# Reordered first layer norm and hi/lo split feeding the first query tiles, and a new matmul order in the wide up-projection

A Trainium2 kernel in raw Bass, reviewed for correctness before it was run.

## The reference

~~~python
import jax, jax.numpy as jnp
from jax import lax
import numpy as np
D_MODEL = 2048
BATCH = 1
SEQ = 256
DEPTH = 1
D_MIX = D_MODEL
D_CONF = D_MIX // 2
D_SC = D_MIX - D_CONF
CONF_KERNEL = 31
SC_KERNEL = 3
D_IN_PROJ = 2 * D_CONF + 3 * D_SC
PEER_HEADS = 8
N_KEYS = 128
N_EXPERTS = N_KEYS * N_KEYS
D_KEY = 256
D_HALF = D_KEY // 2
TOPK_HALF = 16
TOPK = 16
TOKEN_BLOCK = 128
LN_EPS = 1e-5
DEEPNORM_ALPHA = (2.0 * DEPTH) ** 0.25
DEEPNORM_BETA = (8.0 * DEPTH) ** -0.25
kernel_name = 'hybrid_conformer_shortconv_peer_layer'
def layer_norm(x, g, b):
    xf = x.astype(jnp.float32)
    mu = jnp.mean(xf, axis=-1, keepdims=True)
    var = jnp.mean(jnp.square(xf - mu), axis=-1, keepdims=True)
    y = (xf - mu) * lax.rsqrt(var + LN_EPS) * g.astype(jnp.float32) + b.astype(jnp.float32)
    return y.astype(x.dtype)
def causal_depthwise_conv(x, w, b):
    k, c = w.shape
    y = lax.conv_general_dilated(
        x, w[:, None, :].astype(x.dtype), window_strides=(1,), padding=[(k - 1, 0)],
        dimension_numbers=('NWC', 'WIO', 'NWC'), feature_group_count=c)
    return y + b
def peer_block(x_tok, w_q, sub_keys, peer_u, peer_v):
    t = x_tok.shape[0]
    q = (x_tok @ w_q).reshape(t, PEER_HEADS, 2, D_HALF)
    s = jnp.einsum('thpc,hpnc->thpn', q, sub_keys).astype(jnp.float32)
    s1, i1 = lax.top_k(s[:, :, 0], TOPK_HALF)
    s2, i2 = lax.top_k(s[:, :, 1], TOPK_HALF)
    cand = (s1[..., :, None] + s2[..., None, :]).reshape(t, PEER_HEADS, TOPK_HALF * TOPK_HALF)
    top_s, ci = lax.top_k(cand, TOPK)
    e1 = jnp.take_along_axis(i1, ci // TOPK_HALF, axis=-1)
    e2 = jnp.take_along_axis(i2, ci % TOPK_HALF, axis=-1)
    experts = e1 * N_KEYS + e2
    g = jax.nn.softmax(top_s, axis=-1)
    u_sel = peer_u[experts]
    act = jax.nn.gelu(jnp.einsum('td,thkd->thk', x_tok, u_sel), approximate=False)
    coef = act * g.astype(act.dtype)
    v_sel = peer_v[experts]
    return jnp.einsum('thk,thkd->td', coef, v_sel)
def setup_inputs(seed: int = 0) -> dict:
    key = jax.random.key(seed)
    ks = jax.random.split(key, 20)
    f32 = jnp.float32
    L = DEPTH
    def nrm(k, shape, scale):
        return jax.random.normal(k, shape, f32) * scale
    return {
        'x': jax.random.normal(ks[0], (BATCH, SEQ, D_MODEL), f32),
        'w_in': nrm(ks[1], (L, D_MODEL, D_IN_PROJ), D_MODEL ** -0.5),
        'b_in': nrm(ks[2], (L, D_IN_PROJ), 0.02),
        'conf_conv_w': nrm(ks[3], (L, CONF_KERNEL, D_CONF), CONF_KERNEL ** -0.5),
        'conf_conv_b': nrm(ks[4], (L, D_CONF), 0.02),
        'conf_ln_g': 1.0 + nrm(ks[5], (L, D_CONF), 0.02),
        'conf_ln_b': nrm(ks[6], (L, D_CONF), 0.02),
        'sc_conv_w': nrm(ks[7], (L, SC_KERNEL, D_SC), SC_KERNEL ** -0.5),
        'sc_conv_b': nrm(ks[8], (L, D_SC), 0.02),
        'w_out': nrm(ks[9], (L, D_MIX, D_MODEL), D_MIX ** -0.5 * DEEPNORM_BETA),
        'b_out': nrm(ks[10], (L, D_MODEL), 0.02),
        'ln1_g': 1.0 + nrm(ks[11], (L, D_MODEL), 0.02),
        'ln1_b': nrm(ks[12], (L, D_MODEL), 0.02),
        'w_q': nrm(ks[13], (L, D_MODEL, PEER_HEADS * D_KEY), D_MODEL ** -0.5),
        'sub_keys': nrm(ks[14], (L, PEER_HEADS, 2, N_KEYS, D_HALF), D_HALF ** -0.5),
        'peer_u': nrm(ks[15], (L, N_EXPERTS, D_MODEL), D_MODEL ** -0.5),
        'peer_v': nrm(ks[16], (L, N_EXPERTS, D_MODEL), DEEPNORM_BETA),
        'ln2_g': 1.0 + nrm(ks[17], (L, D_MODEL), 0.02),
        'ln2_b': nrm(ks[18], (L, D_MODEL), 0.02),
    }
def reference(x, w_in, b_in, conf_conv_w, conf_conv_b, conf_ln_g, conf_ln_b,
              sc_conv_w, sc_conv_b, w_out, b_out, ln1_g, ln1_b,
              w_q, sub_keys, peer_u, peer_v, ln2_g, ln2_b):
    splits = [D_CONF, 2 * D_CONF, 2 * D_CONF + D_SC, 2 * D_CONF + 2 * D_SC]
    for l in range(DEPTH):
        h = x @ w_in[l] + b_in[l]
        a_val, a_gate, sc_b, sc_c, sc_h = jnp.split(h, splits, axis=-1)
        a = a_val * jax.nn.sigmoid(a_gate)
        a = causal_depthwise_conv(a, conf_conv_w[l], conf_conv_b[l])
        a = jax.nn.silu(layer_norm(a, conf_ln_g[l], conf_ln_b[l]))
        s = sc_b * causal_depthwise_conv(sc_c * sc_h, sc_conv_w[l], sc_conv_b[l])
        y = jnp.concatenate([a, s], axis=-1) @ w_out[l] + b_out[l]
        x = layer_norm(DEEPNORM_ALPHA * x + y, ln1_g[l], ln1_b[l])
        x_blocks = x.reshape(-1, TOKEN_BLOCK, D_MODEL)
        wq_l, sk_l, u_l, v_l = w_q[l], sub_keys[l], peer_u[l], peer_v[l]
        f = lax.map(lambda xb: peer_block(xb, wq_l, sk_l, u_l, v_l), x_blocks)
        f = f.reshape(x.shape)
        x = layer_norm(DEEPNORM_ALPHA * x + f, ln2_g[l], ln2_b[l])
    return x
_drawn_inputs = setup_inputs
def setup_inputs(seed=0):
    import zlib
    import numpy as np
    out = dict(_drawn_inputs(seed))
    spreads = {}
    factors = {'conf_ln_g': 2.901, 'conf_ln_b': 3.508, 'sc_conv_b': 2.734, 'ln2_g': 2.826, 'ln2_b': 2.842}
    for name, (base, spread) in spreads.items():
        noise = np.random.default_rng([zlib.crc32(name.encode()), seed]).standard_normal(out[name].shape)
        drawn = base * np.exp(spread * noise) if base else spread * noise
        out[name] = __import__('jax').numpy.asarray(drawn.astype(out[name].dtype))
    for name, factor in factors.items():
        out[name] = (out[name] * factor).astype(out[name].dtype)
    return out
~~~

## The kernel before

This version passed the check below.

Parts that the change does not touch are left out, as marked.

~~~python
import concourse.bass as bass
from concourse import mybir
from contextlib import ExitStack
P = 128
T = 256
TB = T // P
D = 2048
KT = D // P
HALF = KT // 2
CONF_TILES = 8
SC_TILES = 8
TAPS = 31
SC_TAPS = 3
HEADS = 8
TOPK = 16
N_KEYS = 128
DCH = 512
NCH = D // DCH
GROUP = 4
GROUPS = N_KEYS // GROUP
BATCH = 8
INNER = 2
OUTER = BATCH // INNER
JOINED = 2
JCOLS = JOINED * DCH
NB = T // BATCH
PICKS = HEADS * TOPK
ROWS = 4
PICKS_IN = 8
PART_OF_TILE = 2
DUMP_ENDS = [16, 32, 48, 64, 80, 96, 112, 120, 124, 127, N_KEYS]
DUMPS = len(DUMP_ENDS)
PARTS = 2
LOWER = 2.0 ** 11
EXPONENT = 0x7F800000
FRACTION = 0x007FFFFF
ONE = 0x3F800000
ALPHA = 2.0 ** 0.25
EPS = 1e-5
RAW = 4
SPLIT = 4
LEAD = 3
HLEAD = LEAD + 1
U_CONF = 0
U_SC = U_CONF + 2 * 2 * CONF_TILES
U_OUT = U_SC + 3 * 2 * SC_TILES
U_Q = U_OUT + NCH * HALF
U_UP = U_Q + 2 * 2 * HEADS
U_DOWN = U_UP + 2 * N_KEYS
U_END = U_DOWN + 2 * NCH * GROUPS
EXP_AT = 5
SEL_AT = 14
U_ROUTED = U_UP + 36
GATE0 = 18
WIDE0 = GATE0
GATE_STEP = 3
COEF0_AT = 122
X1_BACK_AT, PIECE_STEP = 72, 16
DUMP_TILES = [115, 116, 117, 118, 119, 120, 121, 123, 126, 127]
LAST = 4
ORDER = [0, 2, 1, 3]
G_LAST = GROUPS - LAST
G_EARLY = 18
U_LAST = U_DOWN + 2 * NCH * G_LAST
def gate_tile(m):
    return GATE0 + GATE_STEP * m
def gated_tokens(c):
    return BATCH * len([m for m in range(NB) if gate_tile(m) <= c])
def coef_slot(g):
    return g % 2 if g <= G_LAST else 1 + g - G_LAST
def down_unit(g, j):
    if g < G_LAST:
        return U_DOWN + 2 * NCH * g + 2 * ORDER.index(j)
    return U_LAST + 2 * LAST * ORDER.index(j) + 2 * (g - G_LAST)
DOWN_ORDER = [(g, j, h) for g in range(G_LAST) for j in ORDER for h in range(2)] + \
    [(g, j, h) for j in ORDER for g in range(G_LAST, GROUPS) for h in range(2)]
def blocks_of(j):
    return [0] if j < JOINED else [0, 1]
X1_ORDER = [(0, 0), (0, 1), (0, 2), (1, 0), (1, 1), (0, 3), (1, 2), (1, 3)]
X1_HALF = 5
LN2_VECTOR = [(1, 0), (1, 1), (0, 0), (0, 1), (0, 2)]
LN2_POOL = [(1, 2), (1, 3), (0, 3)]
RAW_LATE = 3
RING = RAW + RAW_LATE
U_DEEP = U_DOWN + RAW
def raw_slot(u):
    return (u - U_DEEP) % RING if isinstance(u, int) and u >= U_DEEP else u % RAW
def raw_loads(u):
    before = U_DEEP // RAW if raw_slot(u) < RAW else 0
    return before + (u - U_DEEP) // RING + 1
def raw_before(u):
    if u < U_DEEP:
        return u - RAW
    if u - RING >= U_DEEP:
        return u - RING
    return u - RAW if raw_slot(u) < RAW else None
FIRST = {U_CONF, U_CONF + 1}
UNSPLIT = FIRST | {U_DOWN + 2 * NCH * g + 5 for g in range(4, G_LAST, 2)}
V_UNITS = 2 * JOINED * GROUPS
PICK0 = 13
COPY0, COPY1 = 24, U_DOWN - 8
def unsplit(u):
    return isinstance(u, int) and u in UNSPLIT
def pick_unit(k):
# ... lines 105 to 108 left out
PC_B = 0
PC_CW = PC_B + 2 * CONF_TILES + 3 * SC_TILES
PC_CB = PC_CW + CONF_TILES * TAPS
PC_LG = PC_CB + CONF_TILES
PC_LB = PC_LG + CONF_TILES
PC_SW = PC_LB + CONF_TILES
PC_SB = PC_SW + SC_TILES * SC_TAPS
PC_END = PC_SB + SC_TILES
def build(nc, x_t, x_nat, w_in, w_out, w_q, u_w, v_w, params, sub_keys, b_out, ln1_g, ln1_b, ln2_g, ln2_b, out):
# ... lines 118 to 122 left out
    ALU = mybir.AluOpType
    ACT = mybir.ActivationFunctionType
    AX = mybir.AxisListType
    ds = bass.ds
    ctx = ExitStack()
    with ctx:
        def sb(name, shape, dt, where=ctx):
            return where.enter_context(nc.sbuf_tensor(name, shape, dt))
        def sem(name):
            return ctx.enter_context(nc.semaphore(name))
# ... lines 133 to 161 left out
        xt = sb("xt", [P, KT, 2, T], f32r)
        xt_hi, xt_lo = xt[:, :, 0, :], xt[:, :, 1, :]
        sb("early_pad", [P, 56], f32)
        early = ExitStack()
# ... lines 166 to 229 left out
        x1_dram = nc.dram_tensor("x1_spill", [TB, P, D], f32, kind="Internal").ap()
        hid_dram = nc.dram_tensor("hid_spill", [P * N_KEYS * P, 1], f32, kind="Internal").ap()
        hid_tiles = hid_dram.rearrange("(p c t) o -> p c (t o)", c=N_KEYS, p=P, t=P)
        v_rows = nc.dram_tensor("v_rows", [N_KEYS * N_KEYS, JOINED * DCH], f32, kind="Internal").ap()
        v_rows_of = v_rows.rearrange("(p g e) (j c) -> p g e j c", p=P, e=2, c=DCH)
        psum = ctx.enter_context(nc.psum_tensor("psum", [P, 8, DCH], f32))
# ... lines 236 to 265 left out
        xhi_done = sem("xhi_done")
        xlo_done = sem("xlo_done")
        pool_done = sem("pool_done")
        iota_done = sem("iota_done")
# ... lines 270 to 295 left out
        x1_tr = sem("x1_tr")
        x1hi_done = sem("x1hi_done")
        x1lo_done = sem("x1lo_done")
        x1_out = sem("x1_out")
        res_in = sem("res_in")
# ... lines 301 to 350 left out
        PER_HEAD = 2 * 10 + 2 + 10
# ... lines 352 to 357 left out
        def _(sp):
# ... lines 359 to 410 left out
            for n, (g, j, h) in enumerate(DOWN_ORDER):
# ... lines 412 to 416 left out
                if at == 0 and 0 <= i < TB * NCH:
                    sl = slice(i % NCH * DCH, (i % NCH + 1) * DCH)
                    sp.dma_start(res[:, i // NCH, sl], x1_dram[i // NCH, :, sl]).then_inc(res_in, 16)
                load(U_DOWN + n, v_w[2 * NCH * g + 2 * j + h])
            sp.wait_ge(clo_done, 9)
            for i in range(2 * NCH):
                sl = slice(i // 2 * DCH, (i // 2 + 1) * DCH)
                dst, src = ((ln2g, ln2_g), (ln2b, ln2_b))[i % 2]
                sp.dma_start(dst[:, sl], src[:, sl].to_broadcast([P, DCH])).then_inc(ln2_in, 16)
            for n, (b, d) in enumerate(LN2_VECTOR):
                sp.wait_ge(fin, n + 1)
# ... lines 428 to 431 left out
        def _(pool):
            nc.gpsimd.iota(iota[:, :], [[1, P]], base=0, channel_multiplier=0,
                           allow_small_or_imprecise_dtypes=True).then_inc(iota_done, 1)
            pool.wait_ge(iota_done, 1)
            nc.gpsimd.tensor_copy(iota_t[:, :, :], iota[:, :].unsqueeze(2).to_broadcast([P, P, INNER]))\
# ... lines 437 to 441 left out
            nc.gpsimd.iota(sp_tok[:, :], [[1, 1]], base=0, channel_multiplier=1,
                           allow_small_or_imprecise_dtypes=True).then_inc(tok_done, 1)
            pool.wait_ge(pool_done, 4)
            nc.gpsimd.affine_select(out=ident[:, :], in_=ident[:, :], compare_op=ALU.not_equal, fill=1.0,
# ... lines 446 to 481 left out
            for n, (b, d) in enumerate(LN2_POOL):
                sl = slice(d * DCH, (d + 1) * DCH)
                pool.wait_ge(normed, 2 * n + 2)
                nc.gpsimd.tensor_tensor(res[:, b, sl], res[:, b, sl], ln2g[:, sl], ALU.mult).then_inc(pool_ln, 1)
                pool.wait_ge(pool_ln, n + 1)
                nc.gpsimd.tensor_tensor(res[:, b, sl], res[:, b, sl], ln2b[:, sl], ALU.add).then_inc(fin_pool, 1)
        @block.scalar
        def _(act):
# ... lines 490 to 506 left out
            def x_hi(c):
                act.wait_ge(xt_in[c], 16)
                nc.scalar.activation(xt_hi[:, 4 * c:4 * c + 4, :], xt_raw[:, 4 * c:4 * c + 4, :],
                                     ACT.Copy).then_inc(xhi_done, 1)
            act.dma_start(prm[:, :], params).then_inc(prm_in, 16)
# ... lines 512 to 518 left out
            with act.Fori(0, CONF_TILES // 2) as i:
                for b in range(2):
                    u = U_CONF + 8 * i + 4 * b
                    t = 2 * i + b
                    for s in range(3):
                        hi(u + HLEAD + s, U_CONF + 4 * b + HLEAD + s)
                    act.wait_ge(used, USED0 + u + 4)
                    act.wait_ge(glu_done, GLU0 + t - 1)
                    nc.scalar.activation(sig[:, b, :], bank[2 + b][:, 0:T], ACT.Sigmoid,
                                         bias=prm[:, ds(PC_B + 2 * t + 1, 1)]).then_inc(sig_done, 1)
                    hi(u + HLEAD + 3, U_CONF + 4 * b + HLEAD + 3)
            for s in range(2):
                hi(U_SC + HLEAD + s, U_SC + HLEAD + s)
# ... lines 532 to 572 left out
            nc.scalar.activation(rstd[:, 1, :], mv[:, 1, 1:2], ACT.Sqrt).then_inc(ln_std, 1)
            for n, (b, d) in enumerate(X1_ORDER):
                act.wait_ge(x1_tr, n + 1)
                nc.scalar.activation(xt_hi[:, 4 * d:4 * d + 4, b * P:(b + 1) * P],
                                     x1_bank(b, d)[:, :].rearrange("p (k t) -> p k t", t=P), ACT.Copy)\
                    .then_inc(x1hi_done, 1)
            def scores_out(t):
                act.wait_ge(s_ready, t + 1)
                nc.scalar.activation(s_all[:, t, :], bank[6 + t % 2][:, 0:T], ACT.Copy).then_inc(s_copied, 1)
            for t in range(2 * HEADS):
                u = U_Q + 2 * t
                hi(u + HLEAD, u + HLEAD)
                if t:
# ... lines 586 to 640 left out
            for c in range(N_KEYS):
# ... lines 642 to 657 left out
                if c in DUMP_TILES:
                    dump(DUMP_TILES.index(c))
                if c == COEF0_AT:
                    coef_hi(0)
            for u in range(U_DOWN, U_END):
                if u + HLEAD < U_END and not unsplit(u + HLEAD):
                    hi(u + HLEAD, u + HLEAD)
                if u in coef_at:
# ... lines 666 to 689 left out
        def _(dve):
# ... lines 691 to 693 left out
            def lo(u, slot_u):
                if vector_takes(slot_u):
                    dve.wait_ge(hi_done, u + 1)
                    hi_w, lo_w = parts_of(slot_u)
                    tt(lo_w[:, :], raw_of(slot_u), hi_w[:, :].bitcast(f32),
                       ALU.subtract).then_inc(lo_done[slot_u % SPLIT], lo_step(u))
            def lo_step(u):
# ... lines 701 to 707 left out
            def x_lo(c):
                dve.wait_ge(xhi_done, c + 1)
                tt(xt_lo[:, 4 * c:4 * c + 4, :], xt_raw[:, 4 * c:4 * c + 4, :],
                   xt_hi[:, 4 * c:4 * c + 4, :].bitcast(f32), ALU.subtract).then_inc(xlo_done, 1)
            x_lo(0)
            x_lo(1)
# ... lines 714 to 738 left out
                return x2_place(b, d)
            def columns(x, b, d):
                return x[:, b, d * DCH:(d + 1) * DCH]
            def add_chunk(b, d):
                return link(tt(x1_in(b, d), x1_in(b, d), columns(acc, b, d), ALU.add))
            def chunk_stats(b, d, added, x_in):
                dve.wait_ge(ln_chain, added)
                return link(nc.vector.bn_stats(stats[:, b, d, :], x_in(b, d)))
            def moments(b):
                dve.wait_ge(ln_chain, chain[0])
                dve.wait_ge(ln_chain, link(nc.vector.bn_aggr(mv[:, b, :],
                                                             stats[:, b, :, :].rearrange("p c s -> p (c s)"))))
                nc.vector.tensor_scalar_add(mv[:, b, 1:2], mv[:, b, 1:2], EPS).then_inc(ln_var, 1)
            def inverse(b, count):
                dve.wait_ge(ln_std, count)
                return link(nc.vector.reciprocal(rstd[:, b, :], rstd[:, b, :]))
            def centre(b, d, g, x_in):
                return link(stt(x_in(b, d), x_in(b, d), mv[:, b, 0:1], g[:, d * DCH:(d + 1) * DCH],
                                ALU.subtract, ALU.mult))
            def scale(b, d, b_, needs, done, x_in, x_out):
                dve.wait_ge(ln_chain, needs)
                stt(columns(x_out, b, d), x_in(b, d), rstd[:, b, :], b_[:, d * DCH:(d + 1) * DCH],
                    ALU.mult, ALU.add).then_inc(done, 1)
            def x1_lo(n):
                b, d = X1_ORDER[n]
                dve.wait_ge(x1hi_done, n + 1)
                tt(xt_lo[:, 4 * d:4 * d + 4, b * P:(b + 1) * P], x1_bank(b, d)[:, :].rearrange("p (k t) -> p k t", t=P),
                   xt_hi[:, 4 * d:4 * d + 4, b * P:(b + 1) * P].bitcast(f32), ALU.subtract).then_inc(x1lo_done, 1)
            H1 = 14
            stream_lo(U_CONF + LEAD, 4)
            with dve.Fori(0, CONF_TILES // 2) as i:
                for b in range(2):
                    u = U_CONF + 8 * i + 4 * (b + 1) + LEAD
                    t = 2 * i + b
                    dve.wait_ge(sig_done, t + 1)
                    stt(apad[:, ds(t, 1), TAPS - 1:TAPS - 1 + T].rearrange("p a t -> p (a t)"), bank[b][:, 0:T],
                        prm[:, ds(PC_B + 2 * t, 1)], sig[:, b, :], ALU.add, ALU.mult).then_inc(glu_done, 1)
                    dve.wait_ge(glu_done, GLU0 + t + 1)
                    for s in range(4):
                        for k in range(H1 * s // 4, H1 * (s + 1) // 4):
                            tap(t, k, H1 * t + max(k - 1, 0))
                        lo(u + s, U_CONF + 4 * (b + 1) + LEAD + s)
            dve.wait_ge(xn_in, 16)
            dve.wait_ge(bo_in, 16)
            for b in range(TB):
                stt(acc[:, b, :], acc[:, b, :], ALPHA, bo[:, :], ALU.mult, ALU.add).then_inc(xres_done, 1)
                stream_lo(U_SC + LEAD + 4 + b, 1)
            T1 = H1 * CONF_TILES
            H2 = TAPS - H1
            LO_AT = (1, 4, 7, 10, 13, H2 - 1)
            MIX_AT = 9
            with dve.Fori(0, SC_TILES // 4) as i:
                for b in range(4):
# ... lines 792 to 808 left out
                    for k in range(H2):
# ... lines 810 to 814 left out
                        if k in LO_AT:
                            s = LO_AT.index(k)
                            lo(u + s, U_SC + 6 * (b + 1) + LEAD + s)
                        if k == MIX_AT:
# ... lines 819 to 847 left out
            for h in range(2):
                sl = slice(4 * h, 4 * h + 4)
                tt(cacc[:, 0, sl, :], cacc[:, 0, sl, :], lnt[:, 0, :].unsqueeze(1).to_broadcast([P, 4, T]),
                   ALU.mult).then_inc(cnorm_done, 1)
            stream_lo(o + 13, 1)
# ... lines 853 to 859 left out
            for d in range(NCH - 1):
                stream_lo(lo_next, o + 21 + 4 * d - lo_next)
                lo_next = o + 21 + 4 * d
                dve.wait_ge(used, USED0 + U_OUT + 4 * (NCH + d + 1))
                added = [add_chunk(b, d) for b in range(TB)]
                for b in range(TB):
                    chunk_stats(b, d, added[b], x1_in)
            stream_lo(lo_next, U_Q + LEAD - lo_next)
            def centre1(b, d):
                return centre(b, d, ln_g, x1_in)
            def scale1(b, d, needs):
                scale(b, d, ln_b, needs, x1_done, x1_in, acc)
            d = NCH - 1
            dve.wait_ge(y0_done, 1)
            chunk_stats(0, d, add_chunk(0, d), x1_in)
            moments(0)
            dve.wait_ge(ln1_in, 32)
            c00 = centre1(0, 0)
            inverse(0, 1)
            c01 = centre1(0, 1)
            scale1(0, 0, c01 - 1)
            c02 = centre1(0, 2)
            scale1(0, 1, c01)
            scale1(0, 2, c02)
            dve.wait_ge(used, USED0 + U_Q)
            chunk_stats(1, d, add_chunk(1, d), x1_in)
            moments(1)
            c10 = centre1(1, 0)
            inverse(1, 2)
            c11 = centre1(1, 1)
            scale1(1, 0, c11 - 1)
            c03 = centre1(0, 3)
            scale1(1, 1, c11)
            for n in range(X1_HALF):
                x1_lo(n)
            c12 = centre1(1, 2)
            scale1(0, 3, c03)
            c13 = centre1(1, 3)
            scale1(1, 2, c12)
            scale1(1, 3, c13)
            for n in range(X1_HALF, TB * NCH):
                x1_lo(n)
            NEG = -3.0e38
            def top16(src, rest, v, idx, first):
                steps = [
                    lambda b: nc.vector.max(v(b, 0), src(b)),
                    lambda b: nc.vector.max_index(idx(b, 0), v(b, 0), src(b)),
                    lambda b: nc.vector.match_replace(rest(b), v(b, 0), src(b), NEG),
                    lambda b: nc.vector.max(v(b, 1), rest(b)),
                    lambda b: nc.vector.max_index(idx(b, 1), v(b, 1), rest(b)),
                ]
                needs = [None, 0, 0, 2, 3]
                for n, step in enumerate(steps):
                    for b in range(TB):
                        if needs[n] is not None:
                            dve.wait_ge(rt, first + 2 * needs[n] + b + 1)
                            dve.nop(nofuse=True)
                        step(b).then_inc(rt, 1)
            for t in range(2 * HEADS):
                h, two = t // 2, t % 2
                r0 = PER_HEAD * h + 10 * two
                dve.wait_ge(s_copied, t + 1)
                dve.nop(nofuse=True)
                top16(lambda b: s_all[:, t, b * P:(b + 1) * P],
                      lambda b: srest[:, b, :],
                      lambda b, e: hv[two][:, b, 8 * e:8 * e + 8],
                      lambda b, e: hidx[:, b, t, 8 * e:8 * e + 8], r0)
                if two:
                    r1 = PER_HEAD * h + 20
# ... lines 929 to 933 left out
                    dve.wait_ge(rt, r1 + 2)
                    dve.nop(nofuse=True)
                    top16(lambda b: cand[:, b, :, :].rearrange("p a k -> p (a k)"),
                          lambda b: crest[:, b, :],
                          lambda b, e: tv[:, b, h, 8 * e:8 * e + 8],
                          lambda b, e: tci[:, b, h, 8 * e:8 * e + 8], r1 + 2)
            R = [PER_HEAD * HEADS]
            def link_rt(ins):
# ... lines 942 to 1049 left out
            def gates_in(m):
                e = gate_tile(m)
                sl = slice(BATCH * m, BATCH * (m + 1))
                dve.wait_ge(g_copied, 2 * m + 2)
                stt(hid[:, e:N_KEYS, sl], gate_part(1, e, N_KEYS), 1.0 / LOWER, hid[:, e:N_KEYS, sl],
                    ALU.mult, ALU.add).then_inc(g_added, 1)
                stt(gtmp[:, 0:e, :], gate_part(1, 0, e), 1.0 / LOWER, gtmp[:, 0:e, :],
                    ALU.mult, ALU.add).then_inc(g_added, 1)
                dve.wait_ge(g_added, 2 * m + 2)
                dve.wait_ge(gelu_done, PART_OF_TILE * e)
                tt(hid[:, 0:e, sl], hid[:, 0:e, sl], gtmp[:, 0:e, :], ALU.mult).then_inc(g_folded, 1)
            def add_halves(c):
                dve.wait_ge(used, USED0 + U_UP + 2 * c + 2)
                both = bank[c % 2]
                nc.vector.tensor_reduce(bank[6 + c % 2][:, T:2 * T], both.rearrange("p (a t) -> p t a", a=2), AX.X,
                                        ALU.add).then_inc(halves_added, 1)
            def gate_tile_of(c):
# ... lines 1067 to 1078 left out
            def pick_coefs(n):
                sl = slice(PICKS_IN * n, PICKS_IN * (n + 1))
                dve.wait_ge(act_in[n], 16 * PICKS_IN)
                tt(sp_coef[:, sl], sp_coef[:, sl], sp_once[:, sl], ALU.mult).then_inc(coef_done, 1)
            def pick(k):
                if k % PICKS_IN == 0:
# ... lines 1085 to 1122 left out
            for u in range(U_DOWN, U_END):
                if u + LEAD < U_END and not unsplit(u + LEAD):
                    lo(u + LEAD, u + LEAD)
                if u == U_DOWN:
# ... lines 1127 to 1153 left out
            dve.wait_ge(ln2_in, 16 * 2 * NCH)
            c10 = centre2(1, 0)
            inverse(1, TB + 1)
            rstd_out()
            c11 = centre2(1, 1)
            scale2(1, 0, c10 + 1)
            scale2(1, 1, c11)
            dve.wait_ge(used, USED0 + U_END)
            chunk_stats(0, d, add_down(0, d), x2_in)
            moments(0)
            c00 = centre2(0, 0)
            inverse(0, TB + 2)
            rstd_out()
            c01 = centre2(0, 1)
            scale2(0, 0, c00 + 1)
            c02 = centre2(0, 2)
            scale2(0, 1, c01)
            scale2(0, 2, c02)
        @block.tensor
        def _(pe):
            mm = nc.tensor.matmul
            def stationary_unit(u, slot_u, half, dst, x_ready=None):
                wait_lo(pe, u, slot_u)
                hi_w, lo_w = w_hi[slot_u % SPLIT], w_lo[slot_u % SPLIT]
                for k in range(HALF):
                    kk = HALF * half + k
                    if x_ready and k % 4 == 0:
                        pe.wait_ge(x_ready, kk // 4 + 1)
                    sl = slice(k * P, (k + 1) * P)
                    st, en = half == 0 and k == 0, half == 1 and k == HALF - 1
                    mm(dst, hi_w[:, sl], xt_hi[:, kk, :], start=st, stop=False)
                    mm(dst, hi_w[:, sl], xt_lo[:, kk, :], start=False, stop=False)
                    i = mm(dst, lo_w[:, sl], xt_hi[:, kk, :], start=False, stop=en)
                i.then_inc(used, 1)
            def wide_unit(u, slot_u, half, both):
                wait_lo(pe, u, slot_u)
                hi_w, lo_w = w_hi[slot_u % SPLIT], w_lo[slot_u % SPLIT]
                for k in range(HALF):
                    kk = HALF * half + k
                    sl = slice(k * P, (k + 1) * P)
                    st, en = half == 0 and k == 0, half == 1 and k == HALF - 1
                    x_both = xt[:, kk, :, :].rearrange("p a t -> p (a t)")
                    if not en:
                        mm(both, hi_w[:, sl], x_both, start=st, stop=False)
                    i = mm(both[:, 0:T], lo_w[:, sl], xt_hi[:, kk, :], start=False, stop=False)
                    if en:
                        i = mm(both, hi_w[:, sl], x_both, start=False, stop=True)
                i.then_inc(used, 1)
            pe.wait_ge(pool_done, 5)
            for _ in range(28):
                nc.tensor.transpose(bank[7][:, 0:P], ident[:, :], ident[:, :])
            def first_unit(u, half, dst):
                pe.wait_ge(raw_in[raw_slot(u)], 16)
                for k in range(HALF):
                    kk = HALF * half + k
                    if k % 4 == 0:
                        pe.wait_ge(xt_in[kk // 4], 16)
                    i = mm(dst, raw_of(u)[:, k * P:(k + 1) * P], xt_raw[:, kk, :],
                           start=kk == 0, stop=kk == KT - 1)
                i.then_inc(used, 1)
            def conf_tiles(i):
                for b in range(2):
                    t = 2 * i + b
                    pe.wait_ge(glu_done, GLU0 + t - 1)
                    for w in range(2):
                        for h in range(2):
                            n = 4 * b + 2 * w + h
                            if isinstance(i, int) and U_CONF + n in FIRST:
                                first_unit(U_CONF + n, h, bank[0][:, 0:T])
                            else:
                                stationary_unit(U_CONF + 8 * i + n, U_CONF + n, h, bank[2 * w + b][:, 0:T], xlo_done)
            conf_tiles(0)
            with pe.Fori(1, CONF_TILES // 2) as i:
                conf_tiles(i)
            with pe.Fori(0, SC_TILES // 4) as i:
                for b in range(4):
                    t = 4 * i + b
                    if b < 2:
                        pe.wait_ge(glu_done, GLU0 + CONF_TILES - 1 + b)
                    pe.wait_ge(s_done, S0 + t - 1)
                    for w in range(3):
                        for h in range(2):
                            n = 6 * b + 2 * w + h
                            stationary_unit(U_SC + 24 * i + n, U_SC + n, h, bank[2 * w + b % 2][:, 0:T])
            def out_units(u0, k0, d, first, last):
                whole = not (last and d == NCH - 1)
                for n, blocks in [(n, [0, 1]) for n in range(4)] if whole else [(n, [b]) for b in (0, 1) for n in range(4)]:
                    wait_lo(pe, u0 + n, u0 + n)
                    hi_w, lo_w = w_hi[(u0 + n) % SPLIT], w_lo[(u0 + n) % SPLIT]
                    for k in range(2):
                        kk = k0 + 2 * n + k
                        if u0 < U_OUT + 4:
                            pe.wait_ge(s_done, S0 + kk - CONF_TILES + 1)
                        if u0 == U_OUT + 4 * NCH and k == 0:
                            pe.wait_ge(a_lo_done, n // 2 + 1)
                        st, en = first and n == 0 and k == 0, last and n == 3 and k == 1
                        w1, w2 = hi_w[:, k * DCH:(k + 1) * DCH], lo_w[:, k * DCH:(k + 1) * DCH]
                        for b in blocks:
                            a1, a2 = mix_hi[:, kk, b * P:(b + 1) * P], mix_lo[:, kk, b * P:(b + 1) * P]
                            dst = y_banks[d][b][:, :]
                            mm(dst, a1, w1, start=st, stop=False)
                            mm(dst, a1, w2, start=False, stop=False)
                            i = mm(dst, a2, w1, start=False, stop=en)
                    if 1 in blocks:
                        i.then_inc(used, 1)
                    elif n == 3:
                        i.then_inc(y0_done, 1)
            for d in range(2):
                out_units(U_OUT + 4 * d, CONF_TILES, d, True, False)
            pe.wait_ge(csum_done, 3)
            mm(bank[0][:, 0:T], ones[:, :], cacc[:, 1, 0, :], start=True, stop=True).then_inc(mean_done, 1)
            out_units(U_OUT + 8, CONF_TILES, 2, True, False)
            pe.wait_ge(sqsum_done, 3)
            mm(bank[2][:, 0:T], ones[:, :], cacc[:, 1, 0, :], start=True, stop=True).then_inc(var_done, 1)
            pe.wait_ge(veps_done, 1)
            out_units(U_OUT + 12, CONF_TILES, 3, True, False)
            for d in range(NCH):
                out_units(U_OUT + 16 + 4 * d, 0, d, False, True)
            pe.wait_ge(pool_done, 5)
            def transpose_x1(n):
                b, d = X1_ORDER[n]
                pe.wait_ge(x1_done, n + 1)
                for k in range(4):
                    i = nc.tensor.transpose(x1_bank(b, d)[:, k * P:(k + 1) * P],
                                            acc[:, b, d * DCH + k * P:d * DCH + (k + 1) * P], ident[:, :])
                i.then_inc(x1_tr, 1)
            for n in range(X1_HALF):
                transpose_x1(n)
            pe.wait_ge(keys_in, 16)
            def scores(t):
                pe.wait_ge(qt_done, t + 1)
                if t >= 2:
                    pe.wait_ge(s_copied, t - 1)
                for b in range(TB):
                    i = mm(bank[6 + t % 2][:, b * P:(b + 1) * P], q_t[t % 2][:, b * P:(b + 1) * P],
                           keys[:, N_KEYS * t:N_KEYS * (t + 1)], start=True, stop=True)
                i.then_inc(s_ready, 1)
            def up_half(c, h, c_ring, wide=False):
                u = U_UP + 2 * c + h
                if h == 0 and not (isinstance(c, int) and c < 2):
                    pe.wait_ge(gelu_done, PART_OF_TILE * (c - 1))
                if wide:
                    wide_unit(u, U_UP + 2 * c_ring + h, h, bank[c_ring % 2])
                else:
                    stationary_unit(u, U_UP + 2 * c_ring + h, h, bank[c_ring % 2][:, 0:T])
            pe.wait_ge(x1lo_done, X1_HALF)
            stationary_unit(U_Q, U_Q, 0, bank[4][:, 0:T])
            for n in range(X1_HALF, TB * NCH):
                transpose_x1(n)
            stationary_unit(U_Q + 1, U_Q + 1, 0, bank[5][:, 0:T])
            pe.wait_ge(x1lo_done, 8)
            for t in range(2):
                stationary_unit(U_Q + 2 + t, U_Q + 2 + t, 1, bank[4 + t][:, 0:T])
            scores(0)
            for t in range(2, 2 * HEADS):
                u = U_Q + 2 * t
                pe.wait_ge(qt_done, t - 1)
                stationary_unit(u, u, 0, bank[4 + t % 2][:, 0:T])
                scores(t - 1)
                stationary_unit(u + 1, u + 1, 1, bank[4 + t % 2][:, 0:T])
            pe.wait_ge(qt_done, 2 * HEADS - 1)
            up_half(0, 0, 0)
            scores(2 * HEADS - 1)
            up_half(0, 1, 0)
            pe.wait_ge(qt_done, 2 * HEADS)
            def up(c, c_ring, between=None, wide=False):
                up_half(c, 0, c_ring, wide)
                if between:
                    between()
                up_half(c, 1, c_ring, wide)
            def transpose_selections():
# ... lines 1325 to 1331 left out
            def gate_batch(m):
                pe.wait_ge(oh1_done, m + 1)
                pe.wait_ge(oh2_done, PARTS * m + PARTS)
                if not (isinstance(m, int) and m == 0):
                    pe.wait_ge(g_added, 2 * m)
                for t in range(BATCH):
                    i = mm(bank[2 + t // 2][:, (t % 2) * PARTS * N_KEYS:(t % 2 + 1) * PARTS * N_KEYS], oh1[:, t // INNER, :, t % INNER],
                           oh2g[:, t // INNER, :, :, t % INNER].rearrange("p w e -> p (w e)"), start=True, stop=True)
                i.then_inc(g_done, 1)
            up(1, 1)
# ... lines 1342 to 1346 left out
            def gate_round(i, first):
                for r in range(2 * GATE_STEP):
                    m = 2 * i + r // GATE_STEP
                    up(GATE0 + 2 * GATE_STEP * i + r, r, (lambda: gate_batch(m)) if r % GATE_STEP == 0 else None, True)
            gate_round(0, True)
            with pe.Fori(1, NB // 2) as i:
                gate_round(i, False)
            with pe.Fori((GATE0 + GATE_STEP * NB) // 2, N_KEYS // 2) as i:
                for r in range(2):
                    up(2 * i + r, r, None, True)
            def down(u, ur, j, h, pair, blocks, first=False, last=False):
                wait_lo(pe, u, ur)
                hi_w, lo_w = parts_of(ur)
                hi_c, lo_c = pair
                for e in range(2):
                    w1, w2 = hi_w[:, e * DCH:(e + 1) * DCH], lo_w[:, e * DCH:(e + 1) * DCH]
                    st, en = first and h == 0 and e == 0, last and h == 1 and e == 1
                    n = 2 * h + e
                    for b in blocks:
                        c1, c2 = hi_c[:, n, b * P:(b + 1) * P], lo_c[:, n, b * P:(b + 1) * P]
                        mm(v_bank(j, b), c1, w1, start=st, stop=False)
                        mm(v_bank(j, b), c1, w2, start=False, stop=False)
                        i = mm(v_bank(j, b), c2, w1, start=False, stop=en)
                return i
            def down_unsplit(u, g, j, h, first=False, last=False):
                pe.wait_ge(raw_in[raw_slot(u)], 16 * raw_loads(u))
                for e in range(2):
                    st, en = first and h == 0 and e == 0, last and h == 1 and e == 1
                    i = mm(v_bank(j, 0), hid[:, GROUP * g + 2 * h + e, 0:P], raw_of(u)[:, e * DCH:(e + 1) * DCH],
                           start=st, stop=en)
                return i
            def group(g, slot, first=False):
                pe.wait_ge(clo_done, g + 1)
                for i, j in enumerate(ORDER):
# ... lines 1381 to 1384 left out
                    for h in range(2):
# ... lines 1386 to 1388 left out
                        else:
                            down(u, u, j, h, c_sets[slot], blocks_of(j), first).then_inc(used, 1)
            group(0, 0, True)
            for g in range(1, G_LAST):
                group(g, g % 2)
            for j in ORDER[:-1]:
                for g in range(G_LAST, GROUPS):
# ... lines 1396 to 1399 left out
                    for h in range(2):
                        u = down_unit(g, j) + h
                        down(u, u, j, h, c_sets[coef_slot(g)], blocks_of(j), False, g == GROUPS - 1).then_inc(used, 1)
            for b in (1, 0):
                for g in range(G_LAST, GROUPS):
                    for h in range(2):
                        u = down_unit(g, NCH - 1) + h
                        i = down(u, u, NCH - 1, h, c_sets[coef_slot(g)], [b], False, g == GROUPS - 1)
                        if not b:
                            i.then_inc(used, 1)
                if b:
                    i.then_inc(v1_done, 1)
_OUT_SHAPE = (1, T, D)
def kernel(**inputs):
# ... lines 1414 to 1445 left out
    for name in ("b_out", "ln1_g", "ln1_b", "ln2_g", "ln2_b"):
        laid[name] = a[name].reshape(1, D)
    nc = _bacc.Bacc("TRN2", target_bir_lowering=False, num_devices=1, dynamic_dma_scratch_size=1024)
    arrays, args = {}, []
    for name, value in laid.items():
        value = _np.ascontiguousarray(value)
        arrays[f"in_{name}_dram"] = value
        args.append(nc.dram_tensor(f"in_{name}_dram", value.shape, _mybir.dt.from_np(value.dtype),
                                   kind="ExternalInput").ap())
    args.append(nc.dram_tensor("out_dram", _OUT_SHAPE[1:], _mybir.dt.float32, kind="ExternalOutput").ap())
# ... lines 1456 to 1459 left out
~~~

## The change

The change starts the query projection sooner after the first layer norm. The vector engine splits the transposed x1 chunks in an order that completes column block d=0 for both token blocks, then d=1. The first query unit waits for each column block as it reaches it, where it used to wait for five chunks at once. The wide up-projection now issues its full-width product first for every k, with the half-width correction last in the group, so all k steps have the same form.

~~~diff
--- before.py
+++ after.py
@@ -76,8 +76,9 @@
     [(g, j, h) for j in ORDER for g in range(G_LAST, GROUPS) for h in range(2)]
 def blocks_of(j):
     return [0] if j < JOINED else [0, 1]
 X1_ORDER = [(0, 0), (0, 1), (0, 2), (1, 0), (1, 1), (0, 3), (1, 2), (1, 3)]
+LO_ORDER = [(0, 0), (1, 0), (0, 1), (1, 1), (0, 2), (0, 3), (1, 2), (1, 3)]
 X1_HALF = 5
 LN2_VECTOR = [(1, 0), (1, 1), (0, 0), (0, 1), (0, 2)]
 LN2_POOL = [(1, 2), (1, 3), (0, 3)]
 RAW_LATE = 3
@@ -759,10 +760,10 @@
                 dve.wait_ge(ln_chain, needs)
                 stt(columns(x_out, b, d), x_in(b, d), rstd[:, b, :], b_[:, d * DCH:(d + 1) * DCH],
                     ALU.mult, ALU.add).then_inc(done, 1)
             def x1_lo(n):
-                b, d = X1_ORDER[n]
-                dve.wait_ge(x1hi_done, n + 1)
+                b, d = LO_ORDER[n]
+                dve.wait_ge(x1hi_done, X1_ORDER.index((b, d)) + 1)
                 tt(xt_lo[:, 4 * d:4 * d + 4, b * P:(b + 1) * P], x1_bank(b, d)[:, :].rearrange("p (k t) -> p k t", t=P),
                    xt_hi[:, 4 * d:4 * d + 4, b * P:(b + 1) * P].bitcast(f32), ALU.subtract).then_inc(x1lo_done, 1)
             H1 = 14
             stream_lo(U_CONF + LEAD, 4)
@@ -883,22 +884,21 @@
             scale1(0, 2, c02)
             dve.wait_ge(used, USED0 + U_Q)
             chunk_stats(1, d, add_chunk(1, d), x1_in)
             moments(1)
-            c10 = centre1(1, 0)
-            inverse(1, 2)
+            centre1(1, 0)
+            scale1(1, 0, inverse(1, 2))
             c11 = centre1(1, 1)
-            scale1(1, 0, c11 - 1)
+            scale1(1, 1, c11)
+            for n in range(X1_HALF - 1):
+                x1_lo(n)
             c03 = centre1(0, 3)
-            scale1(1, 1, c11)
-            for n in range(X1_HALF):
-                x1_lo(n)
             c12 = centre1(1, 2)
             scale1(0, 3, c03)
             c13 = centre1(1, 3)
             scale1(1, 2, c12)
             scale1(1, 3, c13)
-            for n in range(X1_HALF, TB * NCH):
+            for n in range(X1_HALF - 1, TB * NCH):
                 x1_lo(n)
             NEG = -3.0e38
             def top16(src, rest, v, idx, first):
                 steps = [
@@ -1177,9 +1177,9 @@
                 hi_w, lo_w = w_hi[slot_u % SPLIT], w_lo[slot_u % SPLIT]
                 for k in range(HALF):
                     kk = HALF * half + k
                     if x_ready and k % 4 == 0:
-                        pe.wait_ge(x_ready, kk // 4 + 1)
+                        pe.wait_ge(*x_ready(kk // 4))
                     sl = slice(k * P, (k + 1) * P)
                     st, en = half == 0 and k == 0, half == 1 and k == HALF - 1
                     mm(dst, hi_w[:, sl], xt_hi[:, kk, :], start=st, stop=False)
                     mm(dst, hi_w[:, sl], xt_lo[:, kk, :], start=False, stop=False)
@@ -1192,14 +1192,13 @@
                     kk = HALF * half + k
                     sl = slice(k * P, (k + 1) * P)
                     st, en = half == 0 and k == 0, half == 1 and k == HALF - 1
                     x_both = xt[:, kk, :, :].rearrange("p a t -> p (a t)")
-                    if not en:
-                        mm(both, hi_w[:, sl], x_both, start=st, stop=False)
-                    i = mm(both[:, 0:T], lo_w[:, sl], xt_hi[:, kk, :], start=False, stop=False)
-                    if en:
-                        i = mm(both, hi_w[:, sl], x_both, start=False, stop=True)
+                    mm(both, hi_w[:, sl], x_both, start=st, stop=en)
+                    i = mm(both[:, 0:T], lo_w[:, sl], xt_hi[:, kk, :], start=False, stop=en, skip_group_check=en)
                 i.then_inc(used, 1)
+            def x_split(c):
+                return xlo_done, c + 1
             pe.wait_ge(pool_done, 5)
             for _ in range(28):
                 nc.tensor.transpose(bank[7][:, 0:P], ident[:, :], ident[:, :])
             def first_unit(u, half, dst):
@@ -1220,9 +1219,9 @@
                             n = 4 * b + 2 * w + h
                             if isinstance(i, int) and U_CONF + n in FIRST:
                                 first_unit(U_CONF + n, h, bank[0][:, 0:T])
                             else:
-                                stationary_unit(U_CONF + 8 * i + n, U_CONF + n, h, bank[2 * w + b][:, 0:T], xlo_done)
+                                stationary_unit(U_CONF + 8 * i + n, U_CONF + n, h, bank[2 * w + b][:, 0:T], x_split)
             conf_tiles(0)
             with pe.Fori(1, CONF_TILES // 2) as i:
                 conf_tiles(i)
             with pe.Fori(0, SC_TILES // 4) as i:
@@ -1295,10 +1294,9 @@
                 if wide:
                     wide_unit(u, U_UP + 2 * c_ring + h, h, bank[c_ring % 2])
                 else:
                     stationary_unit(u, U_UP + 2 * c_ring + h, h, bank[c_ring % 2][:, 0:T])
-            pe.wait_ge(x1lo_done, X1_HALF)
-            stationary_unit(U_Q, U_Q, 0, bank[4][:, 0:T])
+            stationary_unit(U_Q, U_Q, 0, bank[4][:, 0:T], lambda d: (x1lo_done, 2 * d + 2))
             for n in range(X1_HALF, TB * NCH):
                 transpose_x1(n)
             stationary_unit(U_Q + 1, U_Q + 1, 0, bank[5][:, 0:T])
             pe.wait_ge(x1lo_done, 8)
~~~

## The check

The check is the build for the chip, then a run in the instruction-level simulator with its race detector on. The run must end, and the outputs must be finite and agree with the reference within bounds. The ways it can end:

A. it passes
B. a data race: two accesses to the same memory (SBUF, PSUM or DRAM) that nothing orders, a PSUM bank conflict among them
C. a semaphore race: a wait that different increments can meet, or an increment or clear that is not ordered with a wait and can change what the wait sees
D. deadlock or hang: instructions wait on each other for ever, whether the build finds the cycle, the simulator stops, or the run times out
E. NaN or inf turns up in an output or on the way
F. wrong values: finite, but they differ from the reference by more than the check allows
G. a read of memory that was never written or still holds another tile's data, or an access out of bounds
H. the build refuses the kernel: no space, an operand or instruction that the hardware rules do not allow, or a check of the builder such as low-precision accumulation
I. the chip stops the program with an error

## The review, before the run

**Order of the layer norm (safe).** `scale1` still runs (0,0), (0,1), (0,2), (1,0), (1,1), (0,3), (1,2), (1,3). That is `X1_ORDER`, so `transpose_x1(n)` on `x1_done >= n + 1` still matches. `scale1(1, 0, inverse(1, 2))` waits for the reciprocal's link, which follows the link of `centre1(1, 0)`. `scale1(1, 1, c11)` waits for its own centre. The number of `link` calls is unchanged.

**x1_lo waits and deadlock (safe).** The first four calls are (0,0), (1,0), (0,1), (1,1), waiting for `x1hi_done` 1, 4, 2, 5. Copy 5 needs transpose 5, which needs `scale1(1, 1)`, and that is issued before them. The last four wait for 3, 6, 7, 8, after all scales. PE issues transposes 0 to 4 before `U_Q`, and DVE reaches `x1lo_done` 4 without needing `U_Q`. No cycle exists.

**Operands of U_Q (safe).** `lambda d: (x1lo_done, 2 * d + 2)` gives 2 before kk 0..3 and 4 before kk 4..7. Those counts cover d=0 and d=1 of both token blocks, so `xt_hi` and `xt_lo` are ready. `x_split` reproduces the old `xlo_done` wait.

**Destination of U_Q (least trusted).** `x1lo_done` had a second job. It told PE that DVE had finished reading the transposed chunk out of PSUM, so that its bank could be reused. The old `pe.wait_ge(x1lo_done, X1_HALF)` covered five chunks before the first write to `bank[4]`. The new first wait covers only (0,0) and (1,0).

The definition of `x1_bank` is not shown, but the visible code constrains it:

- The eight `y_banks[d][b]` accumulators fill all eight banks.
- `transpose_x1(n)` waits only for `x1_done`. Each chunk's own accumulator is the only bank then free, so `x1_bank(b, d)` must be `y_banks[d][b]`.
- The last two short-conv tiles hold banks 0 to 5 when `out_units(U_OUT, ...)` starts. PE has then waited only for `s_done` of tiles 0 to 5, so `y_banks[0]` should be banks 6 and 7.
- `mm(bank[0]...)` for the mean and `mm(bank[2]...)` for the variance leave banks 0 and 2 to d=3.
- In the old code `U_Q + 1` wrote `bank[5]` knowing only five splits were done. Banks 4 and 5 therefore belong to (0,1), (1,1) or (0,2); the natural layout is d=1 in banks 4 and 5.

In the natural layout `bank[4]` holds (0,1), which is `LO_ORDER[2]`. When `x1lo_done` reaches 2, PE issues `mm(dst, hi_w[:, sl], xt_hi[:, kk, :], start=st, ...)` into `bank[4][:, 0:T]`. DVE at that moment begins the subtraction that reads all 512 columns of `x1_bank(0, 1)`. The wait for 4 comes only at k=4, twelve matmuls too late.

If bank 4 were (1,1) or (0,2), its split would come later still. `wait_lo` for `U_Q` does not help, because the split of that unit waits for none of DVE's x1 splits. The ACT read of (0,1) is ordered, since split 2 waits for `x1hi_done >= 4`. The DVE read is not.

The Trainium skill's PSUM page says a TensorE write and a VectorE access to one bank and quadrant at once is a collision. Tile is not used here, so nothing adds the missing wait. The overwritten columns would also give a wrong `xt_lo`.

**bank[5] and later transposes.** `U_Q + 1` follows the wait for 4. That covers (1,1) if it is bank 5, but would not cover (0,2). Transposes 5 to 7 use their own banks.

**wide_unit.** `start` falls on the full-width product at k=0 of half 0, so all 512 columns are opened together. The last half-width product adds after `stop=True`. By the PSUM page the last-matmul flag has no effect on the written bits, and `skip_group_check=en` disables the group check's complaint. `used` increments on the last instruction, so `add_halves` stays ordered. Summation order barely changes. The small risk is the keyword itself.

**What would clear it.** Only a layout with bank 4 as (0,0) or (1,0) would be safe, and the short-conv banks argue against that.

Chances: A 10%, B 81%, C 1%, D 1%, E 1%, F 2%, G 1%, H 3%, I 0%.

Forecast: B

## The result

The version failed with a data race.

~~~text
PsumBankConflict: PSUM bank conflict (core 0): PE WRITE(psum) and the earlier DVE READ(psum) both use PSUM bank 4, partitions 0-31, and nothing orders them: the earlier instruction is DVE instruction #473 and engine PE is only synchronized with DVE instructions through #472. Two engines may not access one 2048-byte PSUM bank within the same 32-partition quadrant at the same time, reads included and whether or not their bytes overlap (here partitions 0-127 on DVE and 0-127 on PE): the bank is one single-ported RAM per partition and the hardware does not arbitrate. On trn2 the NEFF runs to completion and NRT reports TRAINIUM_NC_ERROR_TYPE_PSUM_COLLISION (NRT_EXEC_COMPLETED_WITH_ERR, code 1004), a colliding read can return corrupted data and a colliding Activation or DVE write is mostly dropped; measured for every pairing of a PE write, an Activation read or write and a DVE read or write in one block, clean across quadrants and across banks. Order the two with a semaphore wait, or put them on different banks. (neuron-cc's scheduler fences such pairs, in a pass concourse does not run; Tile serializes the accesses to each PSUM bank.)
Prior Instruction I-7845 : DVE TensorTensor wait:S[x1hi_done]>=2 out=[dt.float32r@xt_set+2304:[[8192, 128], [512, 4], [1, 128]]] in=[dt.float32@psum_set+2048:[[4096, 128], [1, 512]], dt.float32@xt_set+2048:[[8192, 128], [512, 4], [1, 128]]] op=AluOpType.subtract  update:S[x1lo_done]++1
Current Instruction I-12779 :  PE Matmult wait:S[x1lo_done]>=2 out=[dt.float32@psum_set+2048:[[4096, 128], [1, 256]]] in=[dt.float32r@xt_set:[[8192, 128], [1, 256]], dt.float32r@w_hi0_set:[[1024, 128], [1, 128]]] start_tensor_calc=True stop_tensor_calc=False tile_size=(128, 128) tile_position=(0, 0) 
~~~

## The repair

A later version passed the same check. Against the failing version:

~~~diff
--- before.py
+++ after.py
@@ -71,19 +71,19 @@
 def down_unit(g, j):
     if g < G_LAST:
         return U_DOWN + 2 * NCH * g + 2 * ORDER.index(j)
     return U_LAST + 2 * LAST * ORDER.index(j) + 2 * (g - G_LAST)
 DOWN_ORDER = [(g, j, h) for g in range(G_LAST) for j in ORDER for h in range(2)] + \
     [(g, j, h) for j in ORDER for g in range(G_LAST, GROUPS) for h in range(2)]
 def blocks_of(j):
     return [0] if j < JOINED else [0, 1]
 X1_ORDER = [(0, 0), (0, 1), (0, 2), (1, 0), (1, 1), (0, 3), (1, 2), (1, 3)]
-LO_ORDER = [(0, 0), (1, 0), (0, 1), (1, 1), (0, 2), (0, 3), (1, 2), (1, 3)]
+LO_ORDER = [(0, 0), (0, 1), (1, 0), (1, 1), (0, 2), (0, 3), (1, 2), (1, 3)]
 X1_HALF = 5
 LN2_VECTOR = [(1, 0), (1, 1), (0, 0), (0, 1), (0, 2)]
 LN2_POOL = [(1, 2), (1, 3), (0, 3)]
 RAW_LATE = 3
 RING = RAW + RAW_LATE
 U_DEEP = U_DOWN + RAW
 def raw_slot(u):
     return (u - U_DEEP) % RING if isinstance(u, int) and u >= U_DEEP else u % RAW
 def raw_loads(u):
@@ -1289,19 +1289,19 @@
                 i.then_inc(s_ready, 1)
             def up_half(c, h, c_ring, wide=False):
                 u = U_UP + 2 * c + h
                 if h == 0 and not (isinstance(c, int) and c < 2):
                     pe.wait_ge(gelu_done, PART_OF_TILE * (c - 1))
                 if wide:
                     wide_unit(u, U_UP + 2 * c_ring + h, h, bank[c_ring % 2])
                 else:
                     stationary_unit(u, U_UP + 2 * c_ring + h, h, bank[c_ring % 2][:, 0:T])
-            stationary_unit(U_Q, U_Q, 0, bank[4][:, 0:T], lambda d: (x1lo_done, 2 * d + 2))
+            stationary_unit(U_Q, U_Q, 0, bank[4][:, 0:T], lambda d: (x1lo_done, d + 3))
             for n in range(X1_HALF, TB * NCH):
                 transpose_x1(n)
             stationary_unit(U_Q + 1, U_Q + 1, 0, bank[5][:, 0:T])
             pe.wait_ge(x1lo_done, 8)
             for t in range(2):
                 stationary_unit(U_Q + 2 + t, U_Q + 2 + t, 1, bank[4 + t][:, 0:T])
             scores(0)
             for t in range(2, 2 * HEADS):
                 u = U_Q + 2 * t
~~~

## Which parts matter

Each of these was run through the same check:

- only the part of the repair at lines 80 to 80 (from `LO_ORDER = [(0, 0), (1, 0), (0, 1), (1, 1), (0, 2), (0, 3), (1, 2), (1`) of the failing version: failed with a data race ("RaceCondition: Single-core race (core 0) / READ(xt) without proper synchronization with prior op WRITE(xt) which is Activation instruction #161, but this READ is only synchronized with Activation instructions through #159. / Prior Instruction I-2999 : ACT Activation wait:S[x1_tr]>=4 out=[dt.float32r@xt_set+128:[[8192, 128], [512, 4], [1, 128]]] in=[dt.float32@psum_set+3584:[[4096, 128], [1, 512]], 0, 1, 0] func=ActivationFunctionType.Copy  update:S[x1hi_done]++1")
- only the part of the repair at lines 1298 to 1298 (from `stationary_unit(U_Q, U_Q, 0, bank[4][:, 0:T], lambda d: (x1lo_done, 2 `) of the failing version: passed the check

## Why

The fault is the first wait of the first query unit, `stationary_unit(U_Q, U_Q, 0, bank[4][:, 0:T], lambda d: (x1lo_done, 2 * d + 2))`, taken together with the split order in `LO_ORDER`. The wait covers the unit's inputs only. It also had to guard the unit's output bank.

The tool message pins the layout. `psum` is `[P, 8, DCH]` with 512 columns per bank, so `psum_set+2048` is bank 4. `xt` is `[P, KT, 2, T]`, so one `kk` step is 512 elements. The DVE output `xt_set+2304` is 4 * 512 + 256 + 0: `kk` 4, the lo half, token 0. That is chunk (0,1), so `x1_bank(0, 1)` is bank 4. Its wait `x1hi_done>=2` agrees, since (0,1) stands second in `X1_ORDER`.

In the failing `LO_ORDER`, (0,1) stands third, so its subtraction raises `x1lo_done` from 2 to 3. The quoted PE matmul reads `xt_set` at offset 0 with `start_tensor_calc=True`, writes 256 columns at `psum_set+2048`, and waits only for `x1lo_done>=2`. It may issue once (0,0) and (1,0) are split, while DVE is still reading all 512 columns of bank 4. This matches "DVE instruction #473" against "through #472". The wait for 4 comes at `k` 4, after twelve matmuls have been issued into bank 4.

Before the change, `pe.wait_ge(x1lo_done, X1_HALF)` covered five splits in `X1_ORDER`, (0,1) among them. It guarded both the operands and the bank.

The repair's line 1298, `lambda d: (x1lo_done, d + 3)`, removes the fault. The unit now waits for 3 before `kk` 0..3 and for 4 before `kk` 4..7. In the failing version's own order, 3 covers (0,0), (1,0) and (0,1): both d=0 operands and the reader of bank 4. The fourth split is (1,1), which completes d=1. Run alone, this line passed. It is a real cure, because the DVE read of bank 4 now ends before the first write there.

The repair's line 80 swaps (1,0) and (0,1). Alone it failed. The count 2 then covers (0,0) and (0,1), so bank 4 is free, but (1,0) is not yet ready as an operand. The message shows this: the ACT write at `xt_set+128` is `kk` 0, hi half, token 128, which is (1,0). It waits for `x1_tr>=4` and reads `psum_set+3584`, bank 7.

With line 1298 in place the first three splits form the same set in either order, so line 80 is not needed for the check. It does let the (0,1) split wait for copy 2 without standing behind the (1,0) split, which waits for copy 4. Whether that saves time is not run.

The moved calls around `scale1` (whose own order did not change), `x_split` and the new `wide_unit` order are unchanged in the versions that passed and have nothing to do with the failure.

The evidence does not give the full `x1_bank` map; only banks 4 and 7 are pinned. It also does not show what values the failing version would have computed.

## On a chip

It can fail there too: the Trainium skill's PSUM page says a TensorE write and a VectorE read in one bank and quadrant at once raise `PSUM_COLLISION`, with the run ending in status 1004 and the reader mostly getting wrong data. Even without a same-cycle collision, the code lets the matmul overwrite columns 0 to 255 of bank 4 before the subtraction has read them, which would spoil `xt_lo`. Nothing shown measures how often the two would overlap in this kernel on a chip.

## The review in hindsight

The review was right in letter and cause. The deciding step was to ask what the removed `pe.wait_ge(x1lo_done, X1_HALF)` protected besides the operands: "`x1lo_done` had a second job." It then set `bank[4]` against the split order and found the third split still reading when the count reaches 2.

`x1_bank` was left out, so the bank had to be inferred from the short-conv banks, the mean and variance matmuls and the old `U_Q + 1` wait. The run confirmed the inference: (0,1) is in bank 4, and the line-80 run puts (1,0) in bank 7, in line with the review's guess that `y_banks[0]` should be banks 6 and 7. The layout of bank 4 was the main open point, and the review said so and named which layouts would clear it.

The passing run of line 1298 alone also closes the doubt about `bank[5]`. That unit still follows a wait for only four splits, so bank 5 does not hold (0,2).

## What to carry to other kernels

When a wait is lowered or split into finer steps, list everything the old count ordered: the operands the consumer reads, the earlier readers and writers of the buffer or bank it writes, and the same for later instructions that relied on that wait. Recompute the count for each of these against the new order of increments. When the order behind a counting semaphore changes, any threshold on it may mean a different set. Here, swapping two entries without raising the count only exchanged a bank conflict for an operand race.
